# A change to a kernel

A Trainium2 kernel in raw Bass. Each change is traced through the code before it is run; then its result is given, and at the end why.

## The inputs

From the reference program:

~~~python
D_MODEL = 1024
BATCH = 1
SEQ = 1024
DEPTH = 2
ML_HEADS = 4
ML_DK = 64
ML_DV = 128
ML_CHUNK = 64
CONV_K = 4
GLA_HEADS = 4
GLA_DK = 64
GLA_DV = 128
GLA_CHUNK = 64
GLA_LOWRANK = 16
GLA_TAU = 16.0
ML_QK_W = ML_HEADS * ML_DK
ML_V_W = ML_HEADS * ML_DV
GLA_QK_W = GLA_HEADS * GLA_DK
GLA_V_W = GLA_HEADS * GLA_DV
AB_SPLITS = (2 * ML_QK_W, ML_V_W, ML_V_W, ML_HEADS, ML_HEADS, GLA_QK_W, GLA_QK_W, GLA_V_W, GLA_V_W, GLA_LOWRANK)
AB_IN = sum(AB_SPLITS)
AB_OUT = ML_V_W + GLA_V_W
SWA_Q_HEADS = 16
SWA_KV_HEADS = 2
SWA_HEAD_DIM = 64
SWA_GROUP = SWA_Q_HEADS // SWA_KV_HEADS
WINDOW = 128
ROT_DIM = SWA_HEAD_DIM // 4
ROPE_THETA = 500000.0
QKV_W = (SWA_Q_HEADS + 2 * SWA_KV_HEADS) * SWA_HEAD_DIM
N_GROUPS = 4
EXPERTS_PER_GROUP = 8
N_EXPERTS = N_GROUPS * EXPERTS_PER_GROUP
TOP_K = 2
D_FF_EXPERT = 512
MOE_BLOCK = 128
EPS = 1e-6
kernel_name = "hybrid_mlstm_gla_swa_hmoe"
F32 = jnp.float32
~~~

The reference program's inputs, by name, type and shape:

~~~text
x: float32 [1, 1024, 1024]
positions: int32 [1, 1024]
mix_norm: float32 [2, 1024]
ffn_norm: float32 [2, 1024]
final_norm: float32 [1024]
ab_w_in: float32 [1, 1024, 3096]
ab_conv_w: float32 [1, 4, 512]
ab_conv_b: float32 [1, 512]
ml_igate_b: float32 [1, 4]
ml_fgate_b: float32 [1, 4]
ml_head_norm: float32 [1, 512]
gla_w_lr_up: float32 [1, 16, 256]
gla_gate_b: float32 [1, 256]
gla_head_norm: float32 [1, 512]
ab_w_out: float32 [1, 1024, 1024]
swa_w_qkv: float32 [1, 1024, 1280]
swa_b_qkv: float32 [1, 1280]
swa_sinks: float32 [1, 16]
swa_w_o: float32 [1, 1024, 1024]
swa_b_o: float32 [1, 1024]
router_group_w: float32 [2, 1024, 4]
router_group_b: float32 [2, 4]
router_expert_w: float32 [2, 1024, 32]
router_expert_b: float32 [2, 32]
expert_w_gate: float32 [2, 32, 1024, 512]
expert_w_up: float32 [2, 32, 1024, 512]
expert_w_down: float32 [2, 32, 512, 1024]
~~~

## The kernel

This version passes the check below. Parts that the changes do not touch are left out, as marked.

~~~python
from contextlib import ExitStack
import concourse.bass as bass
from concourse import mybir
F32 = mybir.dt.float32
F32R = mybir.dt.float32r
I32 = mybir.dt.int32
U32 = mybir.dt.uint32
ALU = mybir.AluOpType
ACT = mybir.ActivationFunctionType
AX = mybir.AxisListType
ds = bass.ds
P = 128
BANK = 512
# ... lines 14 to 20 left out
Q_HEADS, KV_HEADS, HEAD_DIM, WINDOW = 16, 2, 64, 128
# ... lines 22 to 68 left out
        self.both, self.before = (exact[:, at:at + 128].rearrange("p (t e) -> p t e", t=4) for at in (768, 896))
# ... lines 70 to 171 left out
def experts(nc, keeper, c, A, layer, R, logits, weight, u_rows, y_rows, raw, raw_ready, over, after, ahead):
# ... lines 173 to 177 left out
    with ExitStack() as ctx:
# ... lines 179 to 349 left out
        def scalar(act):
            def make_hi(unit):
                act.wait_ge(raw_ready[raw_slot(unit)], loaded_count(unit))
                act.wait_ge(unit_done, number(unit) + 1)
                nc.scalar.activation(split[split_slot(unit)][0][:], raw[raw_slot(unit)][:], ACT.Copy).then_inc(hi_ready, 1)
            def x_high(e):
                act.wait_ge(x_turned_s, e + 1)
                nc.scalar.activation(x_hi[:], x_turned[:], ACT.Copy).then_inc(x_hi_s, 1)
# ... lines 358 to 361 left out
            def hid_high(e):
                act.wait_ge(hid_turned_s, e + 2)
                nc.scalar.activation(hid_hi[:], hid_turned[:], ACT.Copy).then_inc(hid_hi_s, 1)
            def copy_y(e, j, down_unit):
                act.wait_ge(unit_done, done_count(down_unit))
                act.wait_ge(y_free, e + 1)
                nc.scalar.activation(y[j][:], y_out[:], ACT.Copy).then_inc(y_copied, 1)
# ... lines 369 to 372 left out
            for half, (turned, done) in enumerate(((first_turned, first_hi), (x_turned_s, x_hi_s))):
                act.wait_ge(turned, 1)
                nc.scalar.activation(x_hi[:, 4 * half:4 * half + 4], x_turned[:, 4 * half:4 * half + 4], ACT.Copy).then_inc(done, 1)
# ... lines 376 to 405 left out
            for cols in row_halves:
                nc.scalar.activation(last_hi[:, cols], y_out[:, cols], ACT.Copy, scale=w_slot[:] if weighted else 1.0).then_inc(last_hi_made, 1)
# ... lines 408 to 504 left out
        def until_last_rows(engine, halves=2):
# ... lines 506 to 527 left out
def experts_over(nc, keeper, c, A, layer, R, u_rows, y_rows):
# ... lines 529 to 532 left out
    with ExitStack() as ctx:
# ... lines 534 to 545 left out
        def each_block(engine, body, first=None, last=None):
# ... lines 547 to 607 left out
        def scalar(act):
            def body(b, e):
# ... lines 610 to 613 left out
                nc.scalar.activation(y[:], y_out[:], ACT.Copy).then_inc(s["y_copied"], 1)
# ... lines 615 to 730 left out
def layer0(nc, c, A, h, row_loads, const_loads, logits, router, gate_rows, u_rows, R, raw_ring, ring_ready, ahead):
    T, SLOTS, RAW, UNITS = 8, 3, 3, 9
    with ExitStack() as ctx:
# ... lines 734 to 789 left out
        bank = lambda n: pairs[n // 2][:, (n % 2) * BANK:(n % 2 + 1) * BANK]
# ... lines 791 to 808 left out
        names = ("rows_ready", "consts_ready", "filled", "by_channel_turned", "by_channel_made", "small_ready", "small_split", "rooted", "rows_made", "turned_u",
# ... lines 810 to 816 left out
                 "o_turned", "o_hi_made", "o_lo_made", "o_made", "h_made", "h_rooted", "r_rows_made", "r_turned", "r_cols_made", "r_done",
# ... lines 818 to 826 left out
        GATES, VALUES, N, GROUPS = 16, 32, 48, 24
# ... lines 828 to 831 left out
        with nc.Block() as block:
# ... lines 833 to 1346 left out
            def _(act):
# ... lines 1348 to 1356 left out
                def u_high(t):
                    act.wait_ge(s["turned_u"], t + 1)
                    a.activation(u_hi[:, t], x_turned[t % 2], ACT.Copy).then_inc(s["u_hi_made"], 1)
                def unit_high(i):
# ... lines 1361 to 1368 left out
                    a.activation(unit_hi[:, place(i)], raw[i % RAW][:], ACT.Copy, scale=c["mix_gain0"][:, i % 8:i % 8 + 1]).then_inc(s["unit_hi_made"], 1)
                def copy_small(half):
# ... lines 1371 to 1374 left out
                    for rows_ in (slice(0, LR_LOW + LOWRANK), slice(IF_HIGH, IF_LOW + 8)):
                        a.activation(small_cols[rows_, half * BANK:(half + 1) * BANK], x[rows_], ACT.Copy).then_inc(s["small_copied"], 1)
# ... lines 1377 to 1464 left out
                def copy_k_end(t):
# ... lines 1466 to 1468 left out
                    a.activation(k_end_rows[:], C_[:, 256:512], ACT.Copy).then_inc(s["k_end_copied"], 1)
                def copy_prob(t):
# ... lines 1471 to 1473 left out
                    a.activation(prob_t[:], C_, ACT.Copy).then_inc(s["prob_copied"], 1)
                def w_high(k):
                    act.wait_ge(w_ready[k], 16)
                    a.activation(w_hi[:, k], w_raw[:, k], ACT.Copy, scale=c["y_gain"][:, k:k + 1]).then_inc(s["w_hi_made"], 1)
                def scale_ml(t):
                    act.wait_ge(s["comb_made"], t + 1)
                    for head in range(4):
                        x = value(t, 0, head * DV, (head + 1) * DV)
                        last = a.activation(x, x, ACT.Copy, scale=inv[:, t, head:head + 1], accum_out=mean[:, t, head:head + 1])
                    last.then_inc(s["ml_scaled"], 1)
                    act.drain()
                def copy_gla(t):
                    act.wait_ge(s["gla_made"], t + 1)
                    a.activation(value(t, 1, 0, BANK).rearrange("p (a o d) -> p o a d", a=2, o=2), gla_out, ACT.Copy).then_inc(s["gla_copied"], 1)
# ... lines 1488 to 1498 left out
                def scale_outputs(t):
                    act.wait_ge(s["rstd_made"], t + 1)
                    for mixer in range(2):
                        for head in range(4):
# ... lines 1503 to 1505 left out
                            else:
                                last = a.activation(x, x, ACT.Copy, scale=factor)
                    last.then_inc(s["rows_scaled"], 1)
                def out_high(u, half):
# ... lines 1510 to 1512 left out
                    a.activation(o_hi[:, 4 * half:4 * half + 4], chunks(out_bank(u, half)), ACT.Copy).then_inc(s["o_hi_made"], 1)
# ... lines 1514 to 1518 left out
                def router_cols(u, half):
# ... lines 1520 to 1522 left out
                    a.activation(r_cols[:, 4 * half:4 * half + 4], chunks(row_bank(u, half)), ACT.Copy).then_inc(s["r_cols_made"], 1)
                def scale_last_rows():
# ... lines 1525 to 1527 left out
                    a.activation(rows_b, rows_b, ACT.Copy, scale=scale[:, T - 1:T]).then_inc(s["last_rows_scaled"], 1)
# ... lines 1529 to 1574 left out
                for u in range(2):
                    act.wait_ge(ring_ready[u], 16)
                    a.activation(ahead.w_hi[u][:], raw_ring[u][:], ACT.Copy).then_inc(ahead.hi_ready, 1)
            @block.vector
            def _(dve):
# ... lines 1580 to 1811 left out
                def out_low(u, half):
                    part = slice(4 * half, 4 * half + 4)
                    dve.wait_ge(s["o_hi_made"], 2 * u + half + 1)
# ... lines 1815 to 1951 left out
def layer1(nc, keeper, before, c, A, h, weight, y_rows, logits, router, u_rows, R, raw_ring, ring_ready, S, ahead):
    n_q, n_kv, half = Q_HEADS * HEAD_DIM, KV_HEADS * HEAD_DIM, ROT // 2
    n_qk, n_heads = n_q + n_kv, Q_HEADS + KV_HEADS
    GROUPS, PER, T = 4, 4, 8
    LAST = GROUPS * T
    OUT = PER * HEAD_DIM
    W_O_AT = {1: (0, 1), 2: (2, 3), 3: (4, 5), 4: (6, 7)}
    with ExitStack() as ctx:
# ... lines 1960 to 1962 left out
            first.sb("before", [P, 5 * 2048])
# ... lines 1964 to 2000 left out
        q_cols, prob_t = [chunks(work[j][:]) for j in range(2)], work[2][:]
# ... lines 2002 to 2015 left out
        names = ("pos_ready", "bias_ready", "bias_o_ready", "kv_ready", "router_ready", "gain_ready", "reduced", "sines", "tables",
                 "rows_in", "last_in", "half_in", "half_turned", "half_hi", "half_lo", "combined", "rooted", "u_turned", "hi_made", "f_made", "lo_made", "kv_scaled", "w_hi_made", "w_split",
                 "qkv_made", "taken", "rotated", "h_biased", "k_turned", "keys_made", "q_turned", "q_copied",
                 "scored", "masked_made", "tops_made", "prob_made", "inv_made", "even_normed", "odd_normed", "prob_turned", "prob_copied", "out_ready", "q_next",
                 "o_hi_made", "o_lo_made", "o_made", "h_made", "h_rooted", "r_rows_made", "r_turned", "r_cols_made",
# ... lines 2021 to 2033 left out
        def w_high(act, u):
            act.wait_ge(w_ready[u], 16)
            before.until_last_unit(act, 4 + u // 2)
            for k in (2 * u, 2 * u + 1):
                last = nc.scalar.activation(w_hi[:, k], w_in_raw[u][:, k % 2], ACT.Copy, scale=c["mix_gain1"][:, k:k + 1])
# ... lines 2039 to 2079 left out
        def sync(sp):
# ... lines 2081 to 2108 left out
            sp.wait_ge(s["qkv_made"], T)
# ... lines 2110 to 2167 left out
        def tensor(pe):
# ... lines 2169 to 2193 left out
            def make_kv(t):
# ... lines 2195 to 2197 left out
                last.then_inc(s["qkv_made"], 1)
# ... lines 2199 to 2237 left out
            def score(G):
                n, g = G // GROUPS, G % GROUPS
# ... lines 2240 to 2245 left out
                else:
                    pe.wait_ge(s["q_next"], G - GROUPS + 1)
                pe.wait_ge(s["keys_made"], n + 1)
                blocks = range(0 if n else 1, 2)
                for i in range(2):
                    for odd in range(2):
                        part = slice(HEAD_DIM * odd, HEAD_DIM * (odd + 1))
                        at = (2 * odd + i) * 2 * P
                        last = nc.tensor.matmul(scores[:, at + blocks[0] * P:at + 2 * P], q_cols[n % 2][part, 2 * g + i], keys[part, g // 2, n + blocks[0]:n + 2],
                                                start=True, stop=True)
                last.then_inc(s["scored"], 1)
            def turn(G):
                n = G // GROUPS
# ... lines 2259 to 2269 left out
            def weigh(G):
                n, g = G // GROUPS, G % GROUPS
# ... lines 2272 to 2274 left out
                else:
                    pe.wait_ge(s["o_lo_made"], G)
                    if G <= LAST - GROUPS:
                        pe.wait_ge(s["q_next"], G)
# ... lines 2279 to 2282 left out
                if n < T - 1:
                    pe.wait_ge(s["rotated"], n + 2)
                    for i in range(2):
                        last = nc.tensor.transpose(out[:, OUT + i * P:OUT + (i + 1) * P], q[:, n + 1, (2 * g + i) * P:(2 * g + i + 1) * P],
                                                   c["ident"][:])
                last.then_inc(s["out_ready"], 1)
            def project_out(u, b, first, end):
                hi, lo = o_halves[u % 2]
                cols = slice(b * BANK, (b + 1) * BANK)
                for k in range(first, end):
                    if k % 2 == 0 and b == 0:
                        pe.wait_ge(s["o_lo_made"], GROUPS * u + k // 2 + 1)
# ... lines 2295 to 2304 left out
            def turn_rows(u, half):
# ... lines 2306 to 2313 left out
                elif u == T - 2:
                    pe.wait_ge(s["masked_made"], LAST)
# ... lines 2316 to 2321 left out
            def route_product(u, part=range(8)):
                if u == 0:
                    pe.wait_ge(s["router_scaled"], 1)
                if u == T - 2:
                    pe.wait_ge(s["prob_copied"], LAST)
# ... lines 2327 to 2335 left out
            def enter(t):
                pe.wait_ge(s["marked"], t + 1)
                if t == T - 3:
                    pe.wait_ge(s["o_lo_made"], LAST)
                    pe.wait_ge(s["q_next"], LAST - GROUPS)
# ... lines 2341 to 2390 left out
                enter(b)
                idle_turns(18)
            spare = wide[1][:, 2 * BANK:]
            def early_turns(n):
                for k in range(n):
                    nc.tensor.transpose(spare[:, (k % 4) * P:(k % 4 + 1) * P], c["ident"][:], c["ident"][:])
            early_turns(10)
            last_rows(0)
            early_turns(20)
            turn_first()
            for t in range(T - 1):
                project(t)
            turn_first_queries()
            project_last(0, 3)
            score(0)
            project_last(3, 5)
            turn_k(T - 2, k_turn[0])
            score(1)
            project_last(5, 7)
            for n in range(T):
                for g in range(GROUPS):
                    G = GROUPS * n + g
                    if 0 < G < LAST - 2:
                        score(G + 2)
                    between(n, g, 0)
                    turn(G)
                    if G == 0:
                        project_last(7, 8)
                        make_kv(T - 1)
                        weigh(G)
                        score(2)
                    between(n, g, 1)
                    if G > 0:
                        weigh(G)
                    if G == 3:
                        turn_k(T - 1, k_turn[1])
            after_attention()
        def scalar(act):
            a = nc.scalar
            def root_of(t):
                act.wait_ge(s["combined"], t + 1)
                a.activation(squares, h[:, t], ACT.Square, accum_out=c["sums"][:, t:t + 1])
                act.drain()
                a.activation(root[:, t:t + 1], c["sums"][:, t:t + 1], ACT.Sqrt, bias=c["eps"][:], scale=1.0 / 1024).then_inc(s["rooted"], 1)
            def u_high(t):
                act.wait_ge(s["u_turned"], t + 1)
                if t >= 2:
                    act.wait_ge(s["qkv_made"], t - 1)
                a.activation(u_hi[t % 2], turned[:], ACT.Copy).then_inc(s["hi_made"], 1)
            def u_copy(t):
                act.wait_ge(s["lo_made"], t + 1)
                if t >= 1:
                    act.wait_ge(s["qkv_made"], t)
                a.activation(u_cols, turned[:], ACT.Copy).then_inc(s["f_made"], 1)
            def w_o_high(k):
                act.wait_ge(w_ready[k // 2], 32)
                a.activation(w_hi[:, k], w_raw[:, k], ACT.Copy).then_inc(s["w_hi_made"], 1)
            def exponents(G):
                j, first = G % 3, 0 if G >= GROUPS else P
                act.wait_ge(s["tops_made"], G + 1)
                for i in range(PER):
                    span = slice(i * 2 * P + first, (i + 1) * 2 * P)
                    a.activation(masked[j][:, span], masked[j][:, span], ACT.Exp, bias=neg_top[j][:, i:i + 1], accum_out=total[j][:, i:i + 1])
                a.activation(sink_part[j][:], sink_part[j][:], ACT.Exp).then_inc(s["prob_made"], 1)
            def norm_even(G):
                j, first = G % 3, 0 if G >= GROUPS else P
                act.wait_ge(s["inv_made"], G + 1)
                for i in range(2):
                    span = slice(i * 2 * P + first, (i + 1) * 2 * P)
                    last = a.activation(masked[j][:, span], masked[j][:, span], ACT.Copy, scale=inv[j][:, i:i + 1])
                last.then_inc(s["even_normed"], 1)
            def copy_turned(G):
                act.wait_ge(s["prob_turned"], G + 1)
                if G >= 1:
                    act.wait_ge(s["out_ready"], G)
                first = 0 if G >= GROUPS else PER
                a.activation(prob_t.rearrange("p (k q) -> p k q", q=P)[:, first:], turned[:, first:], ACT.Copy).then_inc(s["prob_copied"], 1)
            def out_high(G):
                n, g = G // GROUPS, G % GROUPS
                act.wait_ge(s["out_ready"], G + 1)
# ... lines 2471 to 2476 stand in the diff
                act.drain()
            def h_root(u):
                a.activation(root[:, u:u + 1], c["sums"][:, u:u + 1], ACT.Sqrt, bias=c["eps"][:], scale=1.0 / 1024).then_inc(s["h_rooted"], 1)
            def router_cols(u, half):
                act.wait_ge(s["r_turned"], 2 * u + half + 1)
                if u == 0 and half == 0:
                    act.wait_ge(s["h_biased"], T)
                elif half == 0:
                    act.wait_ge(s["r_made"], u)
                a.activation(r_cols[:, 4 * half:4 * half + 4], four(row_bank(u, half)), ACT.Copy).then_inc(s["r_cols_made"], 1)
            def scale_last_rows():
                rows_b = chunks(r_rows[T - 1])[:, :, 0:64]
                act.wait_ge(s["last_gained"], 1)
                act.wait_ge(s["last_scaled"], 1)
                a.activation(rows_b, rows_b, ACT.Copy, scale=scale[:, T - 1:T]).then_inc(s["last_rows_scaled"], 1)
            w_high(act, 2)
            for half, done, signal in ((0, "half_turned", "half_hi"), (1, "u_turned", "hi_made")):
                part = slice(4 * half, 4 * half + 4)
                act.wait_ge(s[done], 1)
                a.activation(u_hi[0][:, part], turned[:, part], ACT.Copy).then_inc(s[signal], 1)
            w_high(act, 3)
            act.wait_ge(s["kv_ready"], 16)
            for k in range(8):
                last = a.activation(w_kv[:, k], w_kv[:, k], ACT.Copy, scale=c["mix_gain1"][:, k:k + 1])
            last.then_inc(s["kv_scaled"], 1)
            u_copy(0)
            root_of(0)
            for t in range(1, T):
                root_of(t)
                u_high(t)
                u_copy(t)
            act.wait_ge(s["q_turned"], 1)
            a.activation(q_cols[0], turned[:], ACT.Copy).then_inc(s["q_copied"], 1)
            exponents(0)
            norm_even(0)
            exponents(1)
            for G in range(LAST):
                g, w = G % GROUPS, G // GROUPS - 2
                if w >= 0 and g < 2:
                    router_cols(w, g)
                copy_turned(G)
                if w >= 0 and g == 1:
                    h_root(w)
# ... lines 2520 to 2525 stand in the diff
                    norm_even(G + 1)
                if w >= 0 and g == 0:
                    h_squares(w)
                for k in W_O_AT.get(G, ()):
                    w_o_high(k)
            for u in (T - 2, T - 1):
                router_cols(u, 0)
                h_squares(u)
                h_root(u)
                router_cols(u, 1)
            scale_last_rows()
            act.wait_ge(s["o_made"], 2 * T)
            for u in range(2):
                act.wait_ge(ring_ready[u], 16)
                a.activation(ahead.w_hi[u][:], raw_ring[u][:], ACT.Copy).then_inc(ahead.hi_ready, 1)
        def vector(dve):
            v = nc.vector
            def cosines():
                dve.wait_ge(s["sines"], 1)
                v.tensor_tensor(cos[:], half_sin[:], half_sin[:], ALU.mult)
                dve.drain()
                v.tensor_scalar(cos[:], cos[:], -2.0, 1.0, ALU.mult, ALU.add)
                dve.drain()
                dve.sem_inc(s["tables"], 1)
            def rows_in(t):
                j = y_slot(t)
                dve.wait_ge(y_ready[j], 32 * ((t - 1) // 3 + 1) if t else 32)
                v.scalar_tensor_tensor(h[:, t], y[j][0], weight[:, 0, t:t + 1], h[:, t], ALU.mult, ALU.add)
                dve.drain()
                v.scalar_tensor_tensor(h[:, t], y[j][1], weight[:, 1, t:t + 1], h[:, t], ALU.mult, ALU.add).then_inc(s["rows_in" if t == 0 else "combined"], 1)
            def last_in():
                dve.drain()
                for half, signal in enumerate(("half_in", "combined")):
                    cols = slice(half * BANK, (half + 1) * BANK)
                    dve.wait_ge(s["last_in"], half + 1)
                    v.scalar_tensor_tensor(h[:, 0, cols], proj[0][:, cols], before.w_last[:, 0:1], h[:, 0, cols], ALU.mult, ALU.add).then_inc(s[signal], 1)
            def scale_of(t):
                dve.wait_ge(s["rooted"], t + 1)
                v.reciprocal(scale[:, t:t + 1], root[:, t:t + 1])
                dve.drain()
            def w_o_low(k):
                dve.wait_ge(s["w_hi_made"], k + 5)
                v.tensor_tensor(w_lo[:, k], w_raw[:, k], w_hi[:, k].bitcast(F32), ALU.subtract).then_inc(s["w_split"], 1)
            def first_low():
                dve.wait_ge(s["combined"], 1)
                for half, done, signal in ((0, "half_hi", "half_lo"), (1, "hi_made", "lo_made")):
                    part = slice(4 * half, 4 * half + 4)
                    dve.wait_ge(s[done], 1)
                    v.tensor_tensor(u_lo[0][:, part], turned[:, part], u_hi[0][:, part].bitcast(F32), ALU.subtract).then_inc(s[signal], 1)
            def u_low(t):
                dve.wait_ge(s["hi_made"], t + 1)
                v.tensor_tensor(u_lo[t % 2], turned[:], u_hi[t % 2].bitcast(F32), ALU.subtract).then_inc(s["lo_made"], 1)
            def take_qkv(t):
                dve.wait_ge(s["qkv_made"], t + 1)
                if t == 0:
                    dve.wait_ge(s["bias_ready"], 16)
                v.scalar_tensor_tensor(q[:, t], wide[t % 2][:, 0:n_qk], scale[:, t:t + 1], row_a[:, 0:n_qk], ALU.mult, ALU.add).then_inc(s["taken"], 1)
                v.scalar_tensor_tensor(vals[:, t], wide[t % 2][:, n_qk:n_qk + n_kv], scale[:, t:t + 1], row_a[:, n_qk:], ALU.mult, ALU.add)\
                    .then_inc(s["taken"], 1)
            def store_keys(t, src):
                dve.wait_ge(s["k_turned"], t + 1)
                for kv in range(KV_HEADS):
                    for odd in range(2):
                        last = v.tensor_copy(keys[HEAD_DIM * odd:HEAD_DIM * (odd + 1), kv, t + 1], src[HEAD_DIM * kv:HEAD_DIM * (kv + 1)])
                last.then_inc(s["keys_made"], 1)
            def mask(G):
                g, j, first = G % GROUPS, G % 3, 0 if G >= GROUPS else 1
                by_head = lambda x: x.rearrange("p (h b k) -> p h b k", h=PER, b=2)[:, :, first:].rearrange("p h b k -> p h (b k)")
                dve.wait_ge(s["scored"], G + 1)
                if G >= 3:
                    dve.wait_ge(s["prob_turned"], G - 2)
                v.scalar_tensor_tensor(by_head(masked[j]), by_head(scores), HEAD_DIM ** -0.5, bc(c["swa_add"][:, first:].rearrange("p b k -> p (b k)"), 1, PER), ALU.mult, ALU.add)\
                    .then_inc(s["masked_made"], 1)
                dve.drain()
                v.tensor_reduce(top[j][:], by_head(masked[j]), AX.X, ALU.max)
                dve.drain()
                ordered = lambda x: x[:, PER * g:PER * (g + 1)].rearrange("p (i o) -> p o i", o=2)
                pairs = lambda x: x[:].rearrange("p (o i) -> p o i", o=2)
                v.scalar_tensor_tensor(pairs(neg_top[j]), pairs(top[j]), -1.0, ordered(neg_sinks), ALU.mult, ALU.min)
                dve.drain()
                v.tensor_tensor(pairs(sink_part[j]), ordered(c["sinks"]), pairs(neg_top[j]), ALU.add).then_inc(s["tops_made"], 1)
            def denominators(G):
                j, first = G % 3, 0 if G >= GROUPS else P
                dve.wait_ge(s["prob_made"], G + 1)
                v.tensor_tensor(inv[j][:], total[j][:], sink_part[j][:], ALU.add)
                dve.drain()
                v.reciprocal(inv[j][:], inv[j][:]).then_inc(s["inv_made"], 1)
                dve.drain()
                for i in range(2, PER):
                    span = slice(i * 2 * P + first, (i + 1) * 2 * P)
                    last = v.tensor_scalar(masked[j][:, span], masked[j][:, span], inv[j][:, i:i + 1], None, ALU.mult)
                last.then_inc(s["odd_normed"], 1)
# ... lines 2618 to 2630 stand in the diff
                dve.wait_ge(s["h_biased"], u + 1)
                v.tensor_tensor(h[:, u, part], h[:, u, part], product[:, part], ALU.add).then_inc(s["h_made"], 1)
            def h_scale(u):
                dve.wait_ge(s["h_rooted"], u + 1)
                last = v.reciprocal(scale[:, u:u + 1], root[:, u:u + 1])
                if u == T - 1:
                    last.then_inc(s["last_scaled"], 1)
                dve.drain()
            by_chunk = lambda x: x.rearrange("p (q k) -> p k q", k=8)
            def normed_rows(u):
                if u == 0:
                    dve.wait_ge(s["gain_ready"], 16)
                in_rows = lambda x: x.rearrange("p (q k) -> p q k", k=8)
                v.scalar_tensor_tensor(r_rows[u].rearrange("p (k q) -> p q k", k=8), in_rows(h[:, u]), scale[:, u:u + 1], in_rows(row_a[:, 0:1024]), ALU.mult, ALU.mult)\
                    .then_inc(s["r_rows_made"], 1)
            def gain_last_rows():
                v.tensor_tensor(chunks(r_rows[T - 1])[:, :, 0:64], by_chunk(h[:, T - 1])[:, :, 0:64], by_chunk(row_a[:, 0:1024])[:, :, 0:64], ALU.mult)\
                    .then_inc(s["last_gained"], 1)
            def norm_last_rows():
                v.scalar_tensor_tensor(chunks(r_rows[T - 1])[:, :, 64:P], by_chunk(h[:, T - 1])[:, :, 64:P], scale[:, T - 1:T], by_chunk(row_a[:, 0:1024])[:, :, 64:P],
                                       ALU.mult, ALU.mult).then_inc(s["r_rows_made"], 1)
            def take_logits(u, t_ranked, t_entered):
                dve.wait_ge(s["r_made"], u + 1)
                if t_ranked >= 0:
                    dve.wait_ge(s["ranked"], t_ranked + 1)
                if t_entered >= 0:
                    dve.wait_ge(s["entered"], t_entered + 1)
                last = v.scalar_tensor_tensor(logits[:, u], logits_at(u), scale[:, u:u + 1], c["router_b"][:, 1], ALU.mult, ALU.add)
                if t_ranked >= 0:
                    last = take_ranks(v, R, t_ranked, ranks_at(t_ranked))
                if t_entered >= 0:
                    last = take_entries(v, R, t_entered, entered_at(t_entered))
                last.then_inc(s["logits_made"], 1)
                dve.drain()
            def choose_one(t):
                choose_first(v, dve, c, R, logits, t)
            def choose_two(t):
                choose_second(v, dve, c, R, t).then_inc(s["chosen"], 1)
            def mark(t):
                mark_places(v, dve, c, R, t).then_inc(s["marked"], 1)
            def entries_of(t):
                dve.wait_ge(s["entered"], t + 1)
                take_entries(v, R, t, entered_at(t))
            def ranks_of(t):
                dve.wait_ge(s["ranked"], t + 1)
                take_ranks(v, R, t, ranks_at(t))
                dve.drain()
            rows_in(0)
            last_in()
            first_low()
            w_low(dve, 1)
            w_low(dve, 2)
            rows_in(1)
            w_low(dve, 3)
            cosines()
            for t in range(T):
                if t >= 1:
                    take_qkv(t - 1)
                if t + 1 < T:
                    u_low(t + 1)
                if 2 * t + 2 < T:
                    rows_in(2 * t + 2)
                scale_of(t)
                if 1 <= t < T - 1:
                    store_keys(t - 1, k_turn[(t - 1) % 2])
                if 2 * t + 3 < T:
                    rows_in(2 * t + 3)
            mask(0)
            store_keys(T - 2, k_turn[0])
            mask(1)
            denominators(0)
            for G in range(LAST):
                n, g = G // GROUPS, G % GROUPS
                u, w = n - 1, n - 2
                if G == 0 or G == LAST - 2:
                    denominators(G + 1)
                if 0 < G < LAST - 2:
                    mask(G + 2)
                if G < LAST - 1:
                    out_low(G)
# ... lines 2711 to 2713 left out
                elif G < LAST - 2:
# ... lines 2715 to 2737 left out
            out_low(LAST - 1)
# ... lines 2739 to 2768 left out
    S.sync, S.gpsimd, S.tensor, S.scalar, S.vector, S.sync_early, S.scalar_early, S.vector_early = sync, gpsimd, tensor, scalar, vector, sync_early, scalar_early, vector_early
    S.until_first_tile = until_first_tile
def finish(nc, keeper, before, c, A, h, weight, y_rows, out, S):
    T, ACC, both = 8, 4, (2, 4, 6)
    with ExitStack() as ctx:
# ... lines 2774 to 2821 left out
        def scalar_early(act):
            before.until_last_unit(act, 5)
            for t in range(T):
                for k in (0, 1) if t in both else (1,):
                    last = nc.scalar.activation(diag[:, t, k], c["ident"][:], ACT.Copy, scale=weight[:, k, t:t + 1])
# ... lines 2827 to 2862 left out
    S.sync, S.gpsimd, S.tensor, S.scalar, S.vector, S.sync_early, S.scalar_early, S.vector_early = sync, gpsimd, tensor, scalar, vector, sync_early, scalar_early, vector_early
# ... lines 2864 to 2907 left out
~~~

## The check

Each version is built for the chip and then run in the instruction-level simulator with its race detector on. The run must end, and the outputs must be finite and agree with the reference within bounds. A version can fail by a data race, a semaphore race, a deadlock, NaN or inf, wrong values, a read of memory that it has not written, or a refusal by the build. The simulator fills memory that was never written with NaN and refuses most reads of bytes that still belong to an earlier tile. The race detector takes semaphore waits and drains, with what follows from them, as order. Queue order serves between TensorE's matmuls and transposes, except in the row-tile case below; on another engine it does not order a compute instruction's write after an earlier compute instruction's read, whatever the distance. It also counts as data races, when nothing orders them, two engines on one PSUM bank and 32-partition quadrant, reads included; two matmuls from different row tiles of one tiling mode into one bank and quadrant; and two Pool instructions in which different Q7 cores both read or both write the same 16 partitions, the cores being counted from each operand's start partition. A wait on an engine's compute instruction covers its earlier compute instructions. Most reads of SBUF or PSUM bytes last written under another tensor's name are refused, padding included.

## Change 1, to the kernel above

~~~diff
--- before.py
+++ after.py
@@ -2471,6 +2471,11 @@
                 if n >= 2 and g == 0:
                     act.wait_ge(s["o_made"], 2 * (n - 1))
                 a.activation(o_halves[n % 2][0][:, 2 * g:2 * g + 2], out[:, 0:2 * P].rearrange("p (k q) -> p k q", k=2), ACT.Copy).then_inc(s["o_hi_made"], 1)
+            def next_queries(G):
+                n, g = G // GROUPS, G % GROUPS
+                if G == 0:
+                    act.wait_ge(s["qkv_made"], T)
+                a.activation(q_cols[(n + 1) % 2][:, 2 * g:2 * g + 2], out[:, OUT:BANK].rearrange("p (k q) -> p k q", k=2), ACT.Copy).then_inc(s["q_next"], 1)
             def h_squares(u):
                 act.wait_ge(s["h_made"], 2 * u + 2)
                 a.activation(r_rows[u] if u + 1 < T else work[0][:], h[:, u], ACT.Square, accum_out=c["sums"][:, u:u + 1])
@@ -2520,6 +2525,8 @@
                 if G == 0:
                     norm_even(1)
                 out_high(G)
+                if G < LAST - GROUPS:
+                    next_queries(G)
                 if G + 2 < LAST:
                     exponents(G + 2)
                 if 0 < G < LAST - 1:
@@ -2618,13 +2625,11 @@
             def out_low(G):
                 n, g = G // GROUPS, G % GROUPS
                 hi, lo = o_halves[n % 2]
-                dve.wait_ge(s["o_hi_made"], G + 1)
+                if n < T - 1:
+                    dve.wait_ge(s["q_next"], G + 1)
+                else:
+                    dve.wait_ge(s["o_hi_made"], G + 1)
                 v.tensor_tensor(lo[:, 2 * g:2 * g + 2], out[:, 0:2 * P].rearrange("p (k q) -> p k q", k=2), hi[:, 2 * g:2 * g + 2].bitcast(F32), ALU.subtract).then_inc(s["o_lo_made"], 1)
-                if G == 0:
-                    dve.wait_ge(s["qkv_made"], T)
-                if n < T - 1:
-                    v.tensor_copy(q_cols[(n + 1) % 2][:, 2 * g:2 * g + 2], out[:, OUT:BANK].rearrange("p (k q) -> p k q", k=2))\
-                        .then_inc(s["q_next"], 1)
             def residual(u, b):
                 part = slice(b * BANK, (b + 1) * BANK)
                 dve.wait_ge(s["o_made"], 2 * u + b + 1)
~~~

### Trace

1. The hunks, in order.
- Scalar helper: `next_queries(G)` is added. On ACT it reads the PSUM range `out[:, OUT:BANK]` (columns 256 to 511), writes `q_cols[(n + 1) % 2][:, 2 * g:2 * g + 2]` and increments `q_next`. At G = 0 it first waits `qkv_made >= T`.
- Scalar loop: it is called after `out_high(G)` when `G < LAST - GROUPS`, so G = 0..27.
- Vector `out_low(G)`: for n < 7 the wait becomes `q_next >= G + 1`, otherwise it stays `o_hi_made >= G + 1`. The DVE copy, its `q_next` increment and its `qkv_made` wait are removed.

2. Counts. T = 8, GROUPS = 4, LAST = 32. The old copy ran for `n < T - 1`, G = 0..27, one increment each, total 28. The new call runs for G < 28, one increment each. `enter(T-3)` waits `q_next >= LAST - GROUPS` = 28, which is reached. `weigh(28)` waits 28, the last one under `G <= LAST - GROUPS`. `score(31)` waits 31 - 4 + 1 = 28. Only ACT increments `q_next` in the printed lines.

3. Operand legality. The source `out[:, OUT:BANK]` is 256 fp32 columns seen as [P, 2, 128], and the destination is two chunks of 128. `out_high` reads the first half of the same bank with the same rearrangement, and `a.activation(q_cols[0], turned[:], ACT.Copy)` already writes the other operand's kind from ACT. ScalarE may read PSUM and write SBUF. A Copy with no scale changes no value relative to `tensor_copy` at this destination dtype. `out`, `OUT` and `q_cols` are names of the enclosing function, and `BANK` is a name of the module.

4. Can DVE and ACT meet on the `out` bank? The Trainium skill's PSUM page counts even read against read by two engines in one bank and quadrant as a collision. On ACT, `out_high(G)` then `next_queries(G)` read it, both behind `out_ready >= G + 1`. On DVE, `out_low(G)` reads it. At G = 0, DVE waits `q_next >= 1`, an increment attached to the second ACT read; ACT completes in order, so the first read is over too. At G = 13, `q_next >= 14` does the same. At G = 28 there is no second read, and `o_hi_made >= 29` covers the only one. ACT's following access, `out_high(G+1)`, waits `out_ready >= G + 2`, given by `weigh(G+1)`, which waits `o_lo_made >= G + 1`. The changed DVE wait is exactly what keeps the two readers apart.

5. Can PE overwrite `out` during the ACT read? `weigh(G+1)` waits `o_lo_made >= G + 1`, and that subtraction ran after `q_next >= G + 1`. It also waits `q_next` directly up to `weigh(28)`. From `weigh(29)` on, `o_lo_made` rests on `o_hi_made`, the only ACT read left. Ordered.

6. WAR on `q_cols`. `next_queries(G)` overwrites chunks last read by `score(G-4)`. For G = 4: n = 1, the destination is `q_cols[0]` chunks 0 and 1, read by `score(0)`. PE issues `score(0)` before the loop, and `weigh(4)` is later in its queue; ACT has waited `out_ready >= 5`, which covers earlier PE instructions. For G = 27: `q_cols[1]` chunks 6 and 7, read by `score(23)`, issued in iteration 21, before `weigh(27)`. The initial ACT write of `q_cols[0]` reaches the G = 4 write through `q_copied`, PE and `out_ready`, assuming the left-out start of `score` waits `q_copied`; in any case `q_cols[0]` had that same need of the score before.

7. RAW. `score(4)`, issued in PE iteration 2, waits `q_next >= 1` and reads `q_cols[1]` chunks 0 and 1, written by `next_queries(0)`: (0 + 1) % 2 = 1, g = 0. `score(18)` (n = 4, g = 2) waits 15 and reads `q_cols[0]` chunks 4 and 5, written at G = 14 (n = 3, g = 2). They match.

8. What did `work[1]` hold before G = 0? Lines 1964 to 2000, which would show what shares it, are left out. The guard is kept: `qkv_made >= T` is now waited on ACT. PE issues `project_last(7, 8)`, `make_kv(T - 1)`, then `weigh(0)`, so `out_ready >= 1` implies it already.

9. The removed DVE wait on `qkv_made`. Did later DVE code lean on it? `take_qkv` has its own wait `t + 1`. Beyond that, DVE now waits `q_next >= 1`, and ACT gave that only after `qkv_made >= 8`, so the order is inherited.

10. Did waiters of `q_next` use it as proof of DVE progress? It used to follow `o_lo_made` of the same G. `weigh` and `enter` wait on both semaphores. `score(G)` waits `q_next >= G - 3`; the old implied DVE point was `out_low(G-4)`, i.e. `o_lo_made >= G - 3`. PE already waited that in `weigh(G-3)`, issued in the previous iteration: for `score(4)`, `weigh(1)` waited `o_lo_made >= 1`. Nothing is lost in the printed uses. Left-out lines may hold others; they are not printed.

11. Later reuse of the buffers. `h_squares(7)` writes `work[0]`, which is `q_cols[0]`, on ACT. Its last query write is G = 23 (n = 5). Is that write-after-write, now on one engine, ordered by more than the queue? The G = 23 write leads by `q_next >= 24` to DVE, then `o_lo_made`, PE and `o_made`, then `h_made >= 16`, on which `h_squares(7)` waits. Any engine following a later DVE semaphore also follows `out_low(G)`, hence ACT's copy.

12. Deadlock at the start. DVE: `denominators(1)` needs `exponents(1)`, which is before ACT's loop. `out_low(0)` needs `next_queries(0)`. ACT before that: `copy_turned(0)` needs `turn(0)`; `norm_even(1)` needs `inv_made >= 2` from `denominators(1)`, which precedes `out_low(0)`; `out_high(0)` needs `weigh(0)`. None needs `out_low(0)`. ACT's `exponents(2)` comes after `next_queries(0)`, so `mask(2)`, whose call is in left-out lines, cannot close a ring through it.

13. Deadlock in the middle, G = 10. DVE issues `mask(12)`, which needs `score(12)` with `q_next >= 9`, given in ACT iteration 8. Then `out_low(10)` needs `q_next >= 11`: ACT is past `exponents(11)`, whose `mask(11)` is in DVE iteration 9, and `weigh(10)` needs `o_lo_made >= 10`, from DVE iteration 9. `router_cols` and `copy_turned` keep their place ahead of `out_high`, which DVE already awaited. At G = 27 the same holds; at G = 28 the wait falls back to `o_hi_made`. No new back edge appears, since the added copy waits only on PE work already required by `out_high`.

14. Weighing. No fault was found. The riskiest new access is ACT's second read of the `out` bank beside the DVE subtraction; `dve.wait_ge(s["q_next"], G + 1)` closes it, and `pe.wait_ge(s["o_lo_made"], G)` closes the PE side. The remaining risk lies in unprinted users of `q_next` or of `work[1]`. The forecast is that the version passes.

Verdict before the run: it passes the check (chance of passing: 92 in 100).

### Result

The version passed the check. It also gave the right result on a Trainium2 chip.

## Why change 1 passed

A near version failed with a data race:

~~~text
PsumBankConflict: PSUM bank conflict (core 0): DVE READ(l1_wide0) and the earlier Activation READ(l1_wide0) both use PSUM bank 4, partitions 0-31, and nothing orders them: the earlier instruction is Activation instruction #804 and engine DVE is only synchronized with Activation instructions through #803.
Prior Instruction I-9216 : ACT Activation wait:S[l1_qkv_made]>=8 out=[dt.float32@l1_work4_set:[[1024, 128], [1, 256]]] in=[dt.float32@l1_wide0_set+1280:[[1536, 128], [1, 256]], 0, 1, 0] func=ActivationFunctionType.Copy  update:S[l1_q_next]++1
[cut]
~~~

From that version to this one:

~~~diff
--- before.py
+++ after.py
@@ -2626,5 +2626,8 @@
                 n, g = G // GROUPS, G % GROUPS
                 hi, lo = o_halves[n % 2]
-                dve.wait_ge(s["o_hi_made"], G + 1)
+                if n < T - 1:
+                    dve.wait_ge(s["q_next"], G + 1)
+                else:
+                    dve.wait_ge(s["o_hi_made"], G + 1)
                 v.tensor_tensor(lo[:, 2 * g:2 * g + 2], out[:, 0:2 * P].rearrange("p (k q) -> p k q", k=2), hi[:, 2 * g:2 * g + 2].bitcast(F32), ALU.subtract).then_inc(s["o_lo_made"], 1)
             def residual(u, b):
~~~

The weak place is one PSUM bank read by two engines. After `out_high(G)`, ACT reads `out[:, OUT:BANK]` in `next_queries(G)`, while DVE subtracts from `out[:, 0:2 * P]` in the same bank. The columns are disjoint, but the PSUM page of the Trainium skill and the check both count read against read in one bank and quadrant as a collision.

The near version kept `dve.wait_ge(s["o_hi_made"], G + 1)` for every G. That increment sits on `out_high`'s activation, one ACT instruction before the query copy. The message shows exactly this: the earlier reader updates `l1_q_next`, waits `l1_qkv_made>=8` (so G = 0) and starts at `+1280`. It is Activation #804, and DVE was synchronized only through #803.

Here `dve.wait_ge(s["q_next"], G + 1)` waits for the second read, and so for the first as well. For n = 7 there is no query copy, so `o_hi_made` is enough. In the other direction, ACT's next reads need `out_ready >= G + 2` from `weigh(G + 1)`, which waits `o_lo_made >= G + 1`. In the kernel before the change, both the subtraction and the query copy were on DVE behind `o_hi_made`, so ACT had no second read to meet.

The trace in hindsight. Step 4 decided it: it counted two ACT reads of the bank, named read against read as a collision, and showed that `q_next` covers both. The near run confirms that pair. Recounted: 28 increments for G = 0..27, `weigh(28)` and `score(31)` both wait 28, `score(18)` waits 15. Step 6 assumed that the left-out start of `score` waits `q_copied`. Step 8 left the other contents of `work[1]` to lines not printed, and step 12 relied on the left-out call of `mask(2)`. The pass settles the doubt about unprinted users of `q_next` and `work[1]` for the check; the chip run gave the right result.

To carry over the rule: when a PSUM read moves to another engine, check every remaining reader of that bank and quadrant, even at disjoint columns, and make its wait cover the last of the other engine's reads that do not themselves wait for this reader, not only an earlier one.
